# Hybrid layer stack: gated linear recurrence, feed-forward blocks and chunked RWKV

A Trainium2 kernel in Tile, and a series of changes to it. Each change is traced through the code, then its result is given.

The kernel takes 512 tokens of width 1024 through a gated linear recurrence (`lru`), feed-forward blocks (`ffn`) and an RWKV block (`rwkv`). Projections load weights by DMA, split them into high and low `F32R` parts, and `mm3` sums three matmuls into one of eight PSUM banks. Smaller jobs are Python generators in three lanes, which `background` advances between matmuls; this fixes the order in which instructions are traced. In `rwkv_chunks`, `step(n)` works on chunk n of group 0 and chunk n - 1 of group 1, on opposite 64-partition halves, while `prep_begin`, `prep_s` and `prep_t` make ready the next chunk. Waits follow from overlapping accesses of tiles in traced order, and some instructions are pinned by `tc.keep_in_program_order`.

## The inputs

The reference program's inputs, by name, type and shape:

~~~text
x: float32 [1, 512, 1024]
lru_norm: float32 [1, 1024]
lru_w_in: float32 [1, 1024, 2048]
lru_b_in: float32 [1, 2048]
lru_conv_w: float32 [1, 4, 1024]
lru_conv_b: float32 [1, 1024]
lru_gate_w: float32 [1, 2, 16, 64, 64]
lru_gate_b: float32 [1, 2, 16, 64]
lru_lambda: float32 [1, 1024]
lru_w_out: float32 [1, 1024, 1024]
lru_b_out: float32 [1, 1024]
rwkv_norm: float32 [1, 1024]
rwkv_mix: float32 [1, 6, 1024]
rwkv_w_rkv: float32 [1, 3, 1024, 1024]
rwkv_w0: float32 [1, 1024]
rwkv_w1: float32 [1, 1024, 64]
rwkv_w2: float32 [1, 64, 1024]
rwkv_a0: float32 [1, 1024]
rwkv_a1: float32 [1, 1024, 64]
rwkv_a2: float32 [1, 64, 1024]
rwkv_g1: float32 [1, 1024, 160]
rwkv_g2: float32 [1, 160, 1024]
rwkv_k_k: float32 [1, 1024]
rwkv_k_a: float32 [1, 1024]
rwkv_r_k: float32 [1, 16, 64]
rwkv_ln_w: float32 [1, 1024]
rwkv_ln_b: float32 [1, 1024]
rwkv_w_out: float32 [1, 1024, 1024]
ffn_norm: float32 [2, 1024]
ffn_w_up: float32 [2, 1024, 6144]
ffn_conv_w: float32 [2, 3, 3072]
ffn_conv_b: float32 [2, 3072]
ffn_w_down: float32 [2, 3072, 1024]
final_norm: float32 [1024]
~~~

## The kernel

This version passes the check below. Parts that the changes do not touch are left out, as marked.

~~~python
from contextlib import ExitStack
import concourse.bass as bass
import concourse.tile as tile
from concourse import mybir
from concourse.masks import make_identity
F32 = mybir.dt.float32
F32R = mybir.dt.float32r
AF = mybir.ActivationFunctionType
ALU = mybir.AluOpType
AX = mybir.AxisListType
PSUM = bass.MemoryType.PSUM
DRAM = bass.MemoryType.DRAM
P = 128
D = 1024
T = 512
KB = D // P
DFF = 3072
FB = DFF // P
C = 64
NC = T // C
EPS = 1e-6
GN_EPS = 64e-5
DECAY_C = 0.6065306597126334
N4 = 21
WARM2 = 4
WARM = 14
PARAMS = [
    [("lru_b_in", 16), ("lru_conv_w", 32), ("lru_conv_b", 8),
# ... lines 29 to 35 left out
class Kernel:
    def __init__(self, ctx, tc, I, out):
        self.ctx, self.tc, self.nc, self.I, self.out = ctx, tc, tc.nc, I, out
    def mm3(self, ps, w, x, start, stop):
        nc = self.nc
        wh, wl = w
        xh, xl = x
        nc.tensor.matmul(ps, wh, xh, start=start, stop=False)
        nc.tensor.matmul(ps, wh, xl, start=False, stop=False)
        nc.tensor.matmul(ps, wl, xh, start=False, stop=stop)
    def push(self, task, lane=0):
        self.tasks[lane].append(task)
    def background(self, n, lane=0):
        tasks = self.tasks[lane]
        self.due[lane] += n
        while self.due[lane] >= 1:
            self.due[lane] -= 1
            while tasks and next(tasks[0], None) is None:
                tasks.pop(0)
    def need(self, what):
        while what not in self.done:
            self.background(1)
    def drain(self):
        for lane, tasks in enumerate(self.tasks):
            while tasks:
                self.background(1, lane)
        self.due = [0, 0, 0]
    def bank(self, name="ps"):
        return self.psum.tile([P, 512], F32, tag="bank", name=name, bufs=8)
    def b4(self, dt, shape, name):
        return self.xsp.tile([P] + list(shape), dt, tag="b4", name=name, bufs=N4)
    def pair(self, name):
        t = self.b4(F32R, (2, T), name)
        return t[:, 0], t[:, 1]
    def split(self, src, hi, lo, dve=False):
        (self.nc.vector.tensor_copy if dve else self.nc.scalar.copy)(hi, src)
        self.nc.vector.tensor_tensor(lo, src, hi.bitcast(F32), ALU.subtract)
    def plan_weights(self):
        I = self.I
        plan = []
        def add(w, r0, c0, k=2):
            plan.append((w[r0 : r0 + k * P, c0 : c0 + D // k].rearrange("(k p) c -> p k c", p=P), k))
        def full(w, groups, rows=8):
            for g in groups:
# ... lines 80 to 112 left out
        self.n_load = self.n_split = self.n_used = 0
    def weights_load(self, upto):
        while self.n_load < min(upto, len(self.plan)):
            i = self.n_load
            src, k = self.plan[i]
            raw = self.b4(F32, (k, D // k), f"raw{i}")
            self.nc.sync.dma_start(raw, src)
            self.loaded[i] = raw
            self.n_load += 1
    def weights_split(self, upto):
        while self.n_split < min(upto, len(self.plan)):
            i = self.n_split
            self.weights_load(i + 1)
            raw = self.loaded.pop(i)
            k = self.plan[i][1]
            hi = self.b4(F32R, (k, D // k), f"wh{i}")
            lo = self.b4(F32R, (k, D // k), f"wl{i}")
            for j in range(k) if i == 0 else [slice(0, k)]:
                self.split(raw[:, j], hi[:, j], lo[:, j])
            self.splitted[i] = (hi, lo)
            self.n_split += 1
    def next_weights(self):
        i = self.n_used
        self.weights_load(i + 3)
        self.weights_split(i + 2)
        self.n_used += 1
        return self.splitted.pop(i)
    def project_gen(self, xs, evac, nob=4, kb=8, kc=2, join=2):
        pss = [self.bank(f"acc{o}") for o in range(nob)]
        n = kb // kc
        for cs in [[c] for c in range(n - join)] + [list(range(max(n - join, 0), n))]:
            ws = [self.next_weights() for _ in cs]
            for o in range(nob):
                for c, (wh, wl) in zip(cs, ws):
                    for k in range(kc):
                        kk = c * kc + k
                        self.mm3(pss[o], (wh[:, k, o * P : (o + 1) * P], wl[:, k, o * P : (o + 1) * P]),
                                 xs[kk], kk == 0, kk == kb - 1)
                        if k % 2:
                            if kk == kb - 1:
                                evac(o, pss[o])
                            last = o == nob - 1 and k == kc - 1 and c == cs[-1]
                            half = len(cs) == 2 and 2 * o + 2 == nob and k == kc - 1 and c == cs[-1]
                            yield c + 1 if last else c if half else 0
    def project(self, *args, after=None, rate=2, rate1=0, **kw):
        for c in self.project_gen(*args, **kw):
            self.background(rate)
            self.background(rate1, 1)
            if c and after:
                after(c - 1)
    def setup(self):
        self.tasks, self.due, self.done = ([], [], []), [0, 0, 0], set()
        nc, tc, ctx = self.nc, self.tc, self.ctx
        self.const = ctx.enter_context(tc.tile_pool(name="const", bufs=1))
        self.psum = ctx.enter_context(tc.tile_pool(name="psum", bufs=1, space=PSUM))
        self.xsp = ctx.enter_context(tc.tile_pool(name="xsp", bufs=1))
        dram = ctx.enter_context(tc.tile_pool(name="dram", bufs=1, space=DRAM))
        self.xd = dram.tile([P, KB, T], F32, name="xd")
        self.tgd = dram.tile([160, T], F32, name="tgd")
        c = self.const
        self.x = c.tile([P, KB, T], F32, name="x")
        self.ident = c.tile([P, P], F32, name="ident")
        make_identity(nc, self.ident)
        self.inv_d = c.tile([P, 1], F32, name="inv_d")
        nc.vector.memset(self.inv_d, 1.0 / D)
        self.mhalf = c.tile([P, 1], F32, name="mhalf")
        nc.scalar.mul(self.mhalf, self.inv_d, -0.5 * D)
        self.pv = c.tile([P, 4 * P], F32, name="pv")
# ... lines 181 to 186 left out
    def load_params(self):
        nc, I = self.nc, self.I
        raw = self.xsp.tile([P, 4, P], F32, tag="sq", name="pvraw", bufs=3)
# ... lines 190 to 206 left out
    def params_rest(self):
# ... lines 208 to 211 left out
        self.om = self.const.tile([P, 48], F32, name="om")
        self.oka = self.const.tile([P, 8], F32, name="oka")
        self.nkk = self.const.tile([P, 8], F32, name="nkk")
# ... lines 215 to 218 left out
    def vec(self, name, i, n=1):
        c = self.col[name] + i
        return self.pv[:, c : c + n]
    def norm_begin(self):
        self.sqacc = self.xsp.tile([P, T], F32, tag="sq", name="sqacc", bufs=3)
    def norm_block(self, cb, gain, room=None):
# ... lines 225 to 231 left out
        else:
            sq = self.xsp.tile([P, T], F32, tag="sq", name="sq", bufs=3)
# ... lines 234 to 236 left out
    def norm_end(self, rbs):
# ... lines 238 to 241 left out
        ms = self.xsp.tile([P, 4], F32, tag="ms", name="ms", bufs=2)
        nc.vector.tensor_scalar(ms, ps[:, :4], EPS, None, ALU.add)
        yield from self.inverse_root(ms, rbs)
    def inverse_root(self, ms, rbs):
        nc = self.nc
        rs = self.xsp.tile([P, 4], F32, tag="rs", name="rs", bufs=2)
# ... lines 248 to 252 left out
        rb = self.xsp.tile([P, T], F32, tag="sq", name="rb", bufs=3)
# ... lines 254 to 256 left out
    def load_x(self):
# ... lines 258 to 260 left out
        ln = self.const.tile([P, 8], F32, name="ln")
        lnr = self.xsp.tile([P, T], F32, tag="sq", name="lnr", bufs=3)[0:8, 0:P]
# ... lines 263 to 274 left out
        def warm(n):
            for i in range(n):
                nc.tensor.transpose(ps[:, i % 4 * P : i % 4 * P + P], self.ident, self.ident)
# ... lines 278 to 281 left out
        self.ssq = self.const.tile([P, 4, 4], F32, name="ssq4")
        xs = []
        def block(cb):
            ps = self.bank("xT")
            for b in range(4):
                nc.tensor.transpose(ps[:, b * P : (b + 1) * P], xin[cb // 2][:, b, cb % 2 * P : cb % 2 * P + P], self.ident)
            hi, lo = self.pair(f"xs{cb}")
            nc.scalar.mul(hi, ps, ln[:, cb : cb + 1])
            nc.vector.scalar_tensor_tensor(lo, ps, ln[:, cb : cb + 1], hi.bitcast(F32), ALU.mult, ALU.subtract)
            xs.append((hi, lo))
            (nc.scalar.copy if cb < 4 else nc.vector.tensor_copy)(self.x[:, cb, :], ps)
        def squares(i):
            for b in range(4):
                sq = self.xsp.tile([P, 256], F32, tag="sq", name="sqin", bufs=3)
                self.tc.keep_in_program_order(nc.scalar.activation(sq, xin[i][:, b, :], AF.Square, accum_out=self.ssq[:, b, i : i + 1]))
        return xs, block, squares, warm
    def lru(self):
        nc, tc, I = self.nc, self.tc, self.I
        xs, block, squares, warm = self.load_x()
        with tc.tile_pool(name="lru", bufs=1) as pool:
            def t(tag, bufs, dt=F32, n=T):
                return pool.tile([P, n], dt, tag=tag, name=tag, bufs=bufs)
            block(0)
            self.weights_split(1)
            warm(WARM2)
            block(1)
            def blocks():
                for cb in range(2, KB):
                    block(cb)
                    yield 1
            gh = pool.tile([P, 2, 8, P], F32R, name="gh")
            gl = pool.tile([P, 2, 8, P], F32R, name="gl")
            nsp, sp, hsp, cb2, nb = (pool.tile([P, 8], F32, name=n) for n in ("nsp8", "sp8", "hsp8", "cb2", "nb"))
            graws = []
            def gate_weights():
                lam = self.vec("lru_lambda", 0, 8)
                y, s, s2 = (pool.tile([P, 8], F32, name=n) for n in ("spy", "sps", "sps2"))
                nc.scalar.activation(y, lam, AF.Abs)
                nc.scalar.activation(y, y, AF.Exp, scale=-1.0)
                nc.vector.tensor_scalar(s, y, 2.0, None, ALU.add)
                nc.vector.reciprocal(s, s)
                nc.vector.tensor_tensor(s, s, y, ALU.mult)
                nc.vector.tensor_tensor(s2, s, s, ALU.mult)
                nc.vector.memset(sp, 1.0 / 17)
                yield 1
                for j in range(7, -1, -1):
                    nc.vector.tensor_tensor(sp, sp, s2, ALU.mult)
                    nc.vector.tensor_scalar(sp, sp, 1.0 / (2 * j + 1), None, ALU.add)
                yield 1
                nc.vector.tensor_tensor(sp, sp, s, ALU.mult)
                nc.vector.tensor_scalar(sp, sp, 16.0, None, ALU.mult)
                nc.vector.tensor_scalar(s, lam, -8.0, 0.0, ALU.mult, ALU.max)
                nc.vector.tensor_tensor(sp, sp, s, ALU.add)
                nc.vector.tensor_scalar(nsp, sp, -1.0, None, ALU.mult)
                nc.vector.tensor_scalar(hsp, sp, 0.5, None, ALU.mult)
                bu = self.vec("lru_b_in", 8, 8)
                nc.vector.tensor_tensor(cb2, self.vec("lru_conv_w", 0, 8), self.vec("lru_conv_w", 8, 8), ALU.add)
                for j in range(2, 4):
                    nc.vector.tensor_tensor(cb2, cb2, self.vec("lru_conv_w", 8 * j, 8), ALU.add)
                nc.vector.tensor_tensor(cb2, cb2, bu, ALU.mult)
                nc.vector.tensor_tensor(cb2, cb2, self.vec("lru_conv_b", 0, 8), ALU.add)
                nc.vector.tensor_scalar(nb, bu, -1.0, None, ALU.mult)
                yield 1
                yield from self.params_rest()
                for g in range(2):
                    graws.append(self.b4(F32, (8, P), "graw"))
                    nc.gpsimd.memset(graws[g], 0.0)
                    for e in range(2):
                        src = I["lru_gate_w"][0, g].rearrange("(b e) c d -> e c b d", e=2)[e]
                        nc.sync.dma_start(graws[g][e * 64 : (e + 1) * 64, :, e * 64 : (e + 1) * 64], src)
                    yield 1
                for g in range(2):
                    self.split(graws[g], gh[:, g], gl[:, g])
                    yield 1
            st, us, rbs, root = {}, {}, [], []
            def first(c):
                if c < 2:
                    squares(2 * c)
                    squares(2 * c + 1)
                    if c == 1:
                        self.params_group(0)
                        self.push(gate_weights())
                        ms = self.xsp.tile([P, 4], F32, tag="ms", name="ms", bufs=2)
# ... lines 365 to 368 left out
                elif c == 2:
                    next(root[0])
            def take(b, ps):
                u = us[b] = t("u", 4, n=T + 3)
                nc.vector.tensor_copy(u[:, 0:3], nb[:, b : b + 1].to_broadcast([P, 3]))
                nc.vector.tensor_tensor(u[:, 3:], ps, rbs[0], ALU.mult)
            def gates(b):
                u = us.pop(b)
                xr = t("xr", 3)
                cw = lambda j: self.vec("lru_conv_w", j * 8 + b)
                nc.vector.tensor_scalar(xr, u[:, 0:T], cw(0), cb2[:, b : b + 1], ALU.mult, ALU.add)
                for j in range(1, 4):
                    nc.vector.scalar_tensor_tensor(xr, u[:, j : j + T], cw(j), xr, ALU.mult, ALU.add)
                yield 1
                xh, xl = t("xrs", 4, F32R), t("xrs", 4, F32R)
                self.split(xr, xh, xl)
                yield 1
                pr, pi = self.bank("pr"), self.bank("pi")
                self.mm3(pr, (gh[:, 0, b, :], gl[:, 0, b, :]), (xh, xl), True, True)
                yield 1
                self.mm3(pi, (gh[:, 1, b, :], gl[:, 1, b, :]), (xh, xl), True, True)
                yield 1
                r, i, th = t("r", 4), t("i", 9), t("th", 4)
                nc.scalar.activation(r, pr, AF.Sigmoid, bias=self.vec("lru_gate_b", b))
                nc.scalar.activation(i, pi, AF.Sigmoid, bias=self.vec("lru_gate_b", 8 + b))
                yield 1
                nc.scalar.activation(th, r, AF.Tanh, scale=hsp[:, b : b + 1])
                nc.vector.tensor_tensor(i, i, xr, ALU.mult)
                st[b] = (r, i, th)
                yield 1
            def recur(bs):
                for b in bs:
                    nc.scalar.activation(st[b][2], st[b][2], AF.Sqrt)
                    nc.vector.tensor_tensor(st[b][1], st[b][1], st[b][2], ALU.mult)
                    yield 1
                for b in bs:
                    r, i, th = st[b]
                    nc.scalar.activation(r, r, AF.Exp, scale=nsp[:, b : b + 1])
                    nc.vector.scalar_tensor_tensor(i, r, 1.0, i, ALU.add, ALU.mult)
                    nc.vector.tensor_tensor_scan(i, r, i, 0.0, ALU.mult, ALU.add)
                    yield 1
# ... lines 410 to 414 left out
            def gated(bs):
# ... lines 416 to 418 left out
                for b in bs:
# ... lines 420 to 423 left out
                    else:
                        ox = pool.tile([P, 2, T], F32R, tag="out", name="out", bufs=4)
                        oh, ol = ox[:, 0], ox[:, 1]
                    self.split(hs, oh, ol)
                    outs[b] = (oh, ol)
                    yield 1
            self.push(blocks())
            for g in range(2):
                self.project(xs, lambda o, ps: take(g * 4 + o, ps), after=None if g else first, rate=1.2, join=2 if g else 1)
                for b in range(4):
                    self.push(gates(g * 4 + b))
                self.push(recur(range(g * 4, g * 4 + 4)))
            for g in range(2):
                self.project(xs, lambda o, ps: branch(g * 4 + o, ps), rate=1.9)
                self.push(gated(range(g * 4, g * 4 + 4)))
            xs2 = {}
            self.norm_begin()
# ... lines 441 to 447 left out
    def ffn(self, l, xs, finish, after=None):
        nc, tc = self.nc, self.tc
        last = l == 1
        with tc.tile_pool(name=f"ffn{l}", bufs=1) as pool:
            def t(tag, bufs, dt=F32, n=T):
                return pool.tile([P, n], dt, tag=tag, name=tag, bufs=bufs)
            rbs, norm = [], []
            gpads = [pool.tile([P, T + 2], F32, name=f"gpad{i}") for i in range(2)]
# ... lines 456 to 458 left out
            if last:
                xtok = pool.tile([P, 4, D], F32, name="xtok")
# ... lines 461 to 476 left out
            def gate_up(third):
                hid = []
                for sub in range(2):
# ... lines 480 to 491 left out
                    def up(o, ps):
# ... lines 493 to 497 left out
                        else:
                            hx = pool.tile([P, 2, T], F32R, tag="hid", name="hid", bufs=12)
# ... lines 500 to 550 left out
    def lora_weights(self):
        nc, I = self.nc, self.I
        self.lora = {}
        def rows(name):
            return I[name][0].rearrange("(k p) c -> p k c", p=P)
        def scaled(t, raw, vec, i, n):
            v = vec[:, i * 8 : i * 8 + 8].unsqueeze(2).to_broadcast([P, KB, n])
            nc.vector.tensor_tensor(t, raw, v, ALU.mult)
# ... lines 559 to 590 left out
    def rwkv(self):
        nc, tc = self.nc, self.tc
        x = self.x
        with tc.tile_pool(name="rbig", bufs=1) as big:
            PC = big.tile([P, KB, NC], F32, name="PC")
            selk = big.tile([P, KB, 32], F32, name="selk")
            early = [big.tile([P, 2, 2, T], F32R, tag=f"LT{i}", name=f"early{i}", bufs=1) for i in range(2)]
            again = lambda name, *shape, dt=F32: big.tile([P] + list(shape), dt, tag=name, name=name, bufs=1)
            self.LT, self.big = lambda i: again(f"LT{i}", 32, C), big
            with tc.tile_pool(name="rl", bufs=1) as pool:
                AR, BK = ([again(f"{part}{i}", 4, 4, 4 * C) for i in range(2)] for part in ("AR", "BK"))
                mk, mr = self.rwkv_lora_k(pool, AR, BK, early)
            LTs = {}
            with tc.tile_pool(name="rk", bufs=1) as pool:
                mv = self.rwkv_krv(pool, mk, mr, AR, BK, PC, selk, LTs)
            with tc.tile_pool(name="rch", bufs=1) as pool:
                return self.rwkv_chunks(pool, mv, AR, BK, PC, selk, LTs, again)
    def mix(self, i, cb, at=None, late=False, dve=(False, False)):
        nc, h = self.nc, self.x
        mt = self.xsp.tile([P, T], F32, tag="sq", name="mt", bufs=3)
# ... lines 611 to 626 left out
    def inner(t, b):
        return t[b // 4][:, b % 4, :, C : 3 * C].rearrange("p c (q t) -> p c q t", t=C)
    @staticmethod
    def outer(t, b):
        return t[b // 4][:, b % 4].rearrange("p c (q t) -> p c q t", t=C)[:, :, 0::3, :]
    @staticmethod
    def bytok(t):
        return t.rearrange("p (c q t) -> p c q t", q=2, t=C)
    def rwkv_lora(self, xs):
        nc = self.nc
        self.drain()
        L = self.lora
# ... lines 639 to 641 left out
        norm = self.norm_end(rbs)
        def first(*keys):
            for key in keys:
                ps[key] = self.bank("l" + key)
# ... lines 646 to 661 left out
    def rwkv_lora_k(self, pool, AR, BK, early):
        nc, I = self.nc, self.I
        (ps, rb), mk = self.first, self.mk
        def shifted(cur, old, name):
            f = pool.tile([P, T], F32, tag="lf", name=name, bufs=2)
            g = pool.tile([P, T + 1], F32, tag="lo", name=name, bufs=1)
# ... lines 668 to 672 left out
        tw, ta = pool.tile([P, T], F32R, name="tw"), pool.tile([P, T], F32R, name="ta")
# ... lines 674 to 681 left out
        def gate():
# ... lines 683 to 686 left out
            f2 = pool.tile([P, T], F32, tag="lf", name="lf2", bufs=2)[0:64]
            f3 = pool.tile([P, T + 1], F32, tag="lo", name="lf3", bufs=1)[0:32]
# ... lines 689 to 695 left out
        def second():
            keep = pool.tile([P, 2, C], F32, name="keep")
# ... lines 698 to 712 left out
            for b in range(KB):
# ... lines 714 to 720 left out
                sg = pool.tile([P, T], F32, tag="sg", name="sg", bufs=2)
# ... lines 722 to 738 left out
    def rwkv_krv(self, pool, mk, mr, AR, BK, PC, selk, LTs):
        nc = self.nc
        def t(tag, bufs):
            return pool.tile([P, T], F32, tag=tag, name=tag, bufs=bufs)
        sel = pool.tile([P, 4, 40], F32, name="sel")
        n8 = pool.tile([P, 4, 40], F32, name="n8")
# ... lines 745 to 755 left out
        for j in range(4):
            nc.tensor.transpose(psb[0:40, j * P : (j + 1) * P], sel[:, j, :], self.ident)
        back = self.b4(F32R, (4 * P,), "back")[0:40]
        nc.scalar.copy(back, psb[0:40, :])
        ppads = [pool.tile([P, NC, C + 1], F32, name=f"ppad{i}") for i in range(2)]
        for pp in ppads:
            nc.vector.memset(pp[:, :, 0:1], 1.0)
        bytok = self.bytok
        def prepare(g):
            ssq = self.bank("ssq")
            sqs = []
            for j in range(4):
                b = g * 4 + j
                pad = ppads[b % 2]
                pp = pad.rearrange("p (c q) t -> p c q t", q=2)
                Lc, rr, a, ko = self.inner(AR, b), self.outer(AR, b), self.inner(BK, b), self.outer(BK, b)
                sq, pinv, fac, kp = t("tmp", 2), t("pinv", 2), t("fac", 1), t("kp", 1)
                nc.scalar.activation(bytok(pinv), Lc, AF.Exp, scale=DECAY_C)
                nc.scalar.activation(bytok(sq), ko, AF.Square, scale=self.vec("rwkv_k_k", b))
                nc.scalar.activation(bytok(fac), a, AF.Identity, bias=self.oka[:, b : b + 1], scale=self.vec("rwkv_k_a", b))
                nc.scalar.activation(pp[:, :, :, 1:], Lc, AF.Exp, scale=-DECAY_C)
                yield 1
                sqs.append(sq)
                for i in (j - 1, j) if j % 2 else ():
                    nc.tensor.matmul(ssq[32 * i : 32 * i + 32, :], sel[:, 0, 0:32], sqs[i], start=True, stop=True, tile_position=(0, 32 * i))
                nc.vector.tensor_tensor(bytok(kp), ko, bytok(pinv), ALU.mult)
                nc.vector.scalar_tensor_tensor(a, a, self.vec("rwkv_k_k", b), bytok(kp), ALU.mult, ALU.mult)
                yield 1
                (nc.vector.tensor_copy if g else nc.scalar.copy)(rr, pp[:, :, :, 1:])
                self.done.add(("r", b))
                nc.vector.tensor_tensor(Lc, ko, pp[:, :, :, 0:C], ALU.mult)
                nc.vector.tensor_tensor(ko, bytok(kp), bytok(fac), ALU.mult)
                nc.scalar.copy(PC[:, b, :], pad[:, :, C])
                yield 1
            ss = t("tmp", 2)
            nc.scalar.copy(ss, ssq)
            yield 1
            pt = self.bank("sst")
            for c in range(4):
                nc.tensor.transpose(pt[:, c * P : (c + 1) * P], ss[:, c * P : (c + 1) * P], self.ident)
            pv = pt.rearrange("p (c j w) -> p c j w", c=4, w=32)[:, :, :, 0:2]
            nc.vector.tensor_scalar(n8[:, :, 0:8].rearrange("p c (j e) -> p c j e", e=2), pv, 1e-24, None, ALU.max)
            for part in (32, 0):
                nc.vector.reciprocal(n8[:, :, part : part + 8], n8[:, :, 0:8])
            yield 1
            pr = self.bank("rec")
            for c in range(4):
                nc.tensor.transpose(pr[0:40, c * P : (c + 1) * P], n8[:, c, :], self.ident)
            rec = self.b4(F32R, (T,), "rec")[0:40]
            nc.scalar.copy(rec, pr[0:40])
            nc.vector.tensor_tensor(rec[32:40], pr[32:40], rec[32:40].bitcast(F32), ALU.subtract)
            yield 1
            for j in range(4):
                b = g * 4 + j
                Lc = self.inner(AR, b)
                pb = self.bank("knb")
                nc.tensor.matmul(pb, back[:, j * P : (j + 1) * P], rec, start=True, stop=True)
                nc.vector.scalar_tensor_tensor(Lc, Lc, self.nkk[:, b : b + 1], bytok(pb), ALU.mult, ALU.mult)
                if j == 3:
                    self.done.add(("prepare", g))
                if j % 2:
                    yield 1
        def ev_r(b, ps):
            self.need(("r", b))
            rr = self.outer(AR, b)
            nc.vector.tensor_tensor(rr, bytok(ps), rr, ALU.mult)
        def trail(i, out, first):
            gen = self.mixes(i, out)
            return lambda c: [next(gen, None) for _ in range(first if c == 0 else 2)]
# ... lines 825 to 833 left out
        return mv
    def project_tokens(self, xs, evac):
        nc = self.nc
        pss = [self.bank(f"acc{o}").rearrange("p (e n) -> p e n", e=2) for o in range(2)]
# ... lines 838 to 852 left out
    def solve(self, H, AR, BK, LTs):
# ... lines 854 to 857 left out
        O = self.b4(F32, (32, 32), "O")
        if H:
            v = self.big.tile([P, 2, 32, 32], F32, tag="LT1", name="DA", bufs=1)
# ... lines 861 to 882 left out
        if not H:
            A = self.b4(F32, (32, 32), "A")
        nc.vector.transpose(A, D0.rearrange("p u t -> p t u"))
        tmp = D0.rearrange("p u t -> p (u t)")
        X = self.b4(F32, (32, 32), "X")
# ... lines 888 to 896 left out
        LT = LTs[H] = self.LT(H)
        nc.vector.transpose(LT[:, :, 0:32].rearrange("p u t -> p t u"), X)
        xn = self.b4(F32, (32, 32), "XN")
        nc.vector.transpose(xn.rearrange("p u s -> p s u"), X.rearrange("p t s -> p s t"))
        yield 1
        for q in range(2):
            hi = slice(q * 64 + 32, q * 64 + 64)
            nc.scalar.copy(LT[hi, :, 32:64], LT[hi, :, 0:32])
            nc.gpsimd.memset(LT[hi, :, 0:32], 0.0)
        yield 1
        m1 = self.b4(F32, (32, 32), "M1")
        lo = [slice(q * 64, q * 64 + 32) for q in range(2)]
        hi = [slice(q * 64 + 32, q * 64 + 64) for q in range(2)]
        bank = lambda name: self.bank(name).rearrange("p (u s) -> p u s", s=32)
        for g in range(2):
            us = slice(g * 16, g * 16 + 16)
            pvs = [bank("m1p") for _ in range(2)]
            for u in range(16):
# ... lines 915 to 922 left out
        for g in range(2):
# ... lines 924 to 931 left out
            for q in range(2):
                nc.scalar.copy(LT[lo[q], us, 32:64], pvs[q][lo[q]])
            yield 1
    def rwkv_chunks(self, pool, mv, AR, BK, PC, selk, LTs, again):
        nc, tc, I = self.nc, self.tc, self.I
        V = self.x.rearrange("p k t -> p (k t)").rearrange("p (c n) -> p c n", c=4)
        half = lambda i: slice(i * 64, i * 64 + 64)
        rts = pool.tile([P, 4, C], F32, name="rts")
        e1 = pool.tile([P, 2, 2, C], F32, name="e1")
        decay = pool.tile([P, KB, 2, NC], F32, name="decay")
        for h in range(2):
            for e in range(2):
                nc.scalar.copy(decay[half(e), :, h, :], PC[half(h)])
        lnws = []
        four = lambda ps: ps.rearrange("p (i t) -> p i t", t=P)
        masks = pool.tile([P, 3, 2, C], F32, name="masks")
        nc.gpsimd.memset(masks, 1.0)
        for q in range(3):
            for e in range(2):
                for z in range(2):
                    if e == z == 1 - q % 2:
                        continue
                    m = masks[half(e), q, z, :]
                    nc.gpsimd.affine_select(m, m, [[1, C]], ALU.is_gt if z != q % 2 else ALU.is_ge, 0.0, base=0, channel_multiplier=-1)
        sets, ytok = {}, {}
        bons = [pool.tile([P, 4, 8], F32, name=f"bon{i}") for i in range(2)]
        def tokens(g):
            n = g * 256
            return self.project_tokens(mv, lambda e, ps: nc.scalar.copy(V[:, 2 * e : 2 * e + 2, n : n + 256], ps))
        def load_lnw(H):
            t = pool.tile([P, 8, C], F32, tag="lnw", name="lnw", bufs=1)
            nc.sync.dma_start(t.rearrange("p b i -> p (b i)"), I["rwkv_ln_w"][0, H * 512 : H * 512 + 512].unsqueeze(0).to_broadcast([P, 512]))
            lnws.append(t)
        def groups(n):
            out = []
            for g in range(2):
                m = n - g
                if 0 <= m < 2 * NC:
                    H, c = m // NC, m % NC
                    out.append((g, slice(2 * g, 2 * g + 2), H, c, c // 2, c % 2))
            return out
        def prep_begin(n):
            W, tu = self.b4(F32, (2, 4, P), "W"), self.b4(F32, (2, 4 * P), "tu")
            sets[n] = (W, *(tu[:, i].rearrange("p (i t) -> p i t", t=P) for i in range(2)))
            for g, bs, H, c, c2, q in groups(n):
                if c == 0:
                    nc.gpsimd.memset(tu[half(1 - q), 1, bs.start * P : bs.stop * P], 0.0)
        def prep_s(n):
            gs = groups(n)
            W = sets[n][0]
            pss = [four(self.bank("s")) for _ in range(2)]
            for i in range(2):
                for part in range(3):
                    for g, bs, H, c, c2, q in gs:
                        for h in range(2):
                            b, z = 2 * g + i, 1 - q if part else q
                            row = slice(q * P + z * C, q * P + z * C + C)
                            col = (slice(0, P), half(q), half(1 - q))[part]
                            w = self.ident[half(h), half(h)] if part == 2 else BK[H][half(h), b, c2, row]
                            nc.tensor.matmul(pss[h][half(z), b, col], w, AR[H][half(h), b, c2, q * P + col.start : q * P + col.stop],
                                             start=True, stop=True, tile_position=(h * 64, z * 64))
            q0, g0, k = gs[0][5], gs[0][0], len(gs)
            mask = masks[:, q0 : q0 + k].rearrange("p q z t -> p q (z t)").unsqueeze(2).to_broadcast([P, k, 2, P])
            two = lambda t: t[:, 2 * g0 : 2 * (g0 + k)].rearrange("p (g i) t -> p g i t", i=2)
            for h in range(2):
                nc.vector.tensor_tensor(two(W[:, h]), two(pss[h]), mask, ALU.mult)
        def prep_t(n):
            gs = groups(n)
            W, tok, uv = sets[n]
            pt = four(self.bank("tr"))
            for g, bs, H, c, c2, q in gs:
                for i in range(2 * g, 2 * g + 2):
                    nc.tensor.transpose(pt[:, i, :], BK[H][:, i, c2, q * P : (q + 1) * P], self.ident)
            bs = slice(gs[0][1].start, gs[-1][1].stop)
            nc.scalar.copy(tok[:, bs], pt[:, bs])
            for g, bs, H, c, c2, q in gs:
                bh = half(1 - q)
                nc.scalar.copy(rts[bh, bs], AR[H][half(q), bs, c2, q * P + q * C : q * P + (q + 1) * C])
                n0 = H * 512 + g * 256
                v = V[half(q), c2, n0 : n0 + 256].rearrange("p (i t) -> p i t", t=P)
                nc.scalar.copy(uv[half(q), bs], v)
        def fill(i):
            for lane in range(3):
                self.background(self.fills[lane][i], lane)
        def step(n, between):
            gs = groups(n)
            W, tok, uv = sets.pop(n)
            more = n < 2 * NC
            heads = [(i, h, G) for i in range(2) for h in range(2) for G in gs]
            late = [(i, h, G) for i in range(2) for h in range(2) for G in gs[::-1]]
            chained = lambda first, ins: ins if first else tc.keep_in_program_order(ins)
            by_head = lambda ps: ps[:, 0:256].rearrange("p (i h t) -> p i h t", h=2, t=C)
            flat = lambda t: t.rearrange("p i h t -> p i (h t)")
            pe = by_head(self.bank("pe"))
            for n_, (i, h, (g, bs, H, c, c2, q)) in enumerate(late):
                bh = half(1 - q)
                chained(n_ == 0, nc.tensor.matmul(pe[bh, i, h], W[:, h, 2 * g + i, bh], uv[:, 2 * g + i, half(h)], start=True, stop=True,
                                                  tile_position=(0, 64 - q * 64)))
            of = slice(0, P) if len(gs) == 2 else half(1 - gs[0][5])
            nc.scalar.copy(e1[of], pe[of])
            if more:
                prep_begin(n + 1)
                prep_s(n + 1)
            if n == NC + 1:
                between()
            fill(0)
            live = [x for x in late if x[2][3] < NC - 1]
            if live:
                pd = by_head(self.bank("pd"))
            for i, h, (g, bs, H, c, c2, q) in live:
                kh, bh = half(q), half(1 - q)
                if c:
                    nc.tensor.matmul(pd[kh, i, h], self.ident[bh, bh], uv[bh, 2 * g + i, half(h)], start=i + h == 0, stop=False,
                                     tile_position=(64 - q * 64, q * 64))
            pu, py = by_head(self.bank("pu")), by_head(self.bank("py"))
            for i, h, (g, bs, H, c, c2, q) in heads:
                kh, bh, b = half(q), half(1 - q), 2 * g + i
                nc.tensor.matmul(pu[bh, i, h], LTs[H][bh, c2 * 8 + b * 2 + h, :], e1[bh, i, h], start=True, stop=True,
                                 tile_position=(64 - q * 64, 64 - q * 64))
                r = rts[bh, b] if h == q else AR[H][bh, b, c2, q * P + q * C : q * P + q * C + C]
                tc.keep_in_program_order(nc.tensor.matmul(py[kh, i, h], r, uv[bh, b, half(h)], start=i + h == 0, stop=False,
                                                          tile_position=(64 - q * 64, q * 64)))
            for g, bs, H, c, c2, q in gs:
                bh = half(1 - q)
                nc.scalar.copy(uv[bh, bs], flat(pu[bh]))
            if more:
                prep_t(n + 1)
            fill(1)
            for n_, (i, h, (g, bs, H, c, c2, q)) in enumerate(live):
                b = 2 * g + i
                chained(n_ == 0, nc.tensor.matmul(pd[half(q), i, h], tok[:, b, half(h)], uv[:, b, half(h)], start=c + i + h == 0, stop=i + h == 2,
                                                  tile_position=(0, q * 64)))
            for g, bs, H, c, c2, q in gs:
                if c < NC - 1:
                    kh = half(q)
                    w = decay[:, H * 4 + 2 * g : H * 4 + 2 * g + 2, :, c : c + 1].to_broadcast([P, 2, 2, C])
                    Sn = sets[n + 1][2][kh, bs].rearrange("p i (h t) -> p i h t", h=2)
                    nc.vector.tensor_tensor(Sn, pd[kh], w[kh], ALU.mult)
            for n_, (i, h, (g, bs, H, c, c2, q)) in enumerate(late):
                kh, b = half(q), 2 * g + i
                chained(n_ == 0 and not live,
                        nc.tensor.matmul(py[kh, i, h], W[:, h, b, kh], uv[:, b, half(h)], start=False, stop=i + h == 2, tile_position=(0, q * 64)))
            for g, bs, H, c, c2, q in gs:
                if g == 0 and q == 0:
                    ytok[H, c2] = pool.tile([P, 4, P], F32, tag="ytok", name="ytok", bufs=3)
                nc.scalar.copy(ytok[H, c2][half(q), bs], flat(py[half(q)]))
            between()
            fill(2)
        def tail(H, c2):
            y = ytok[H, c2].rearrange("p b (h i) -> p (b h) i", h=2)
            wide = lambda ap: ap.unsqueeze(2).to_broadcast([P, 8, C])
            sm = lambda name: self.xsp.tile([P, 8, C], F32, tag="sq", name=name, bufs=3)
            mu, var = (pool.tile([P, 8], F32, tag=k, name=k, bufs=2) for k in ("mu", "var"))
# ... lines 1085 to 1111 left out
        def bonus(H):
            pn = self.bank("bon")
            prs = []
            for i in range(4):
                b = H * 4 + i
                pr = self.xsp.tile([P, T], F32, tag="sq", name="pr", bufs=3)
                nc.vector.tensor_tensor(self.bytok(pr), self.outer(AR, b), self.outer(BK, b), ALU.mult)
                prs.append(pr)
                yield 1
                for j in (i - 1, i) if i % 2 else ():
                    nc.tensor.matmul(pn[32 * j : 32 * j + 32, :], selk[:, H * 4 + j, :], prs[j], start=True, stop=True, tile_position=(0, 32 * j))
            bt = self.xsp.tile([P, T], F32, tag="sq", name="bt", bufs=3)
            nc.scalar.copy(bt, pn)
            yield 1
            pt = self.bank("bont")
            for c in range(4):
                nc.tensor.transpose(pt[:, c * P : (c + 1) * P], bt[:, c * P : (c + 1) * P], self.ident)
            nc.scalar.copy(bons[H].rearrange("p c (j e) -> p c j e", e=2), pt.rearrange("p (c j w) -> p c j w", c=4, w=32)[:, :, :, 0:2])
            self.done.add(("bonus", H))
            yield 1
        def gate_weights():
            tg, tg2, w, w2 = (self.b4(F32, (n,), "g2raw") for n in (T, T, D, D))
            nc.sync.dma_start(tg, self.tgd[0:P, :])
            nc.sync.dma_start(w, I["rwkv_g2"][0, 0:P])
            for e in range(3):
                r = slice(e * 32, e * 32 + 32)
                nc.sync.dma_start(tg2[r], self.tgd[P:160, :])
                nc.sync.dma_start(w2[r], I["rwkv_g2"][0, P:160])
            for _ in range(6):
                yield 1
            tgs = self.pair("tgs")
            self.split(tg, *tgs)
            yield 1
            ts, ws = self.b4(F32R, (T,), "tgs2")[0:96], self.b4(F32R, (D,), "g2s")[0:96]
            for t, raw, r in ((ts, tg2, slice(32, 64)), (ws, w2, slice(64, 96))):
                nc.scalar.copy(t, raw[0:96])
                nc.vector.tensor_tensor(t[r], raw[r], t[r].bitcast(F32), ALU.subtract)
            yield 1
            wp = self.b4(F32R, (D,), "g2h"), self.b4(F32R, (D,), "g2l")
            self.split(w, *wp)
            g2.extend([tgs, ts, wp, ws])
            yield 1
# ... lines 1154 to 1160 left out
        def gate_mul(b, ps):
            yb = self.xsp.tile([P, T], F32, tag="sq", name="yg", bufs=3)
# ... lines 1163 to 1167 left out
        def first_half():
# ... lines 1169 to 1171 left out
            nc.sync.dma_start(xr, self.xd)
            xs = [ys[b] for b in range(4)]
            def ev(b, ps):
                nc.vector.tensor_tensor(xr[:, b, :], xr[:, b, :], ps, ALU.add)
            for g in range(4):
                yield from self.project_gen(xs, lambda o, ps: ev(g * 2 + o, ps), 2, 4, 4)
        N = 2 * NC
        load_lnw(0)
        for g in range(2):
            if g:
                self.push(self.solve(1, AR, BK, LTs), 2)
            for i, _ in enumerate(tokens(g)):
                self.background(0.5)
                self.background(0.8, 2)
                if g == 0 and i == 8:
                    self.need(("prepare", 0))
                    prep_begin(0)
                    prep_s(0)
        prep_t(0)
        for g in range(2, 4):
            self.push(tokens(g), 1)
        while self.tasks[0]:
            self.background(2.2)
            self.background(0.6, 1)
            self.background(0, 2)
        self.push(bonus(0))
        self.push(gate_weights())
        self.push(bonus(1))
        self.fills = ((1.2, 1.1, 0.2), (1.0, 0.9, 1.9), (1.3, 1.8, 2.0))
        tails = []
        def trail():
            for t in list(tails):
                if next(t) == 2:
                    tails.remove(t)
        for n in range(N + 1):
            while n == NC - 1 and self.tasks[1]:
                self.background(1, 1)
            if n == NC:
                self.drain()
                self.fills = ((2.9, 0.5, 2.3), (0.8, 0, 1.3), (0, 0, 0))
            if n == NC + 1:
                load_lnw(1)
            step(n, trail)
            m = n - 1
            if m > 0 and m % 2:
                tails.append(tail(m // NC, m % NC // 2))
                next(tails[-1])
            if n == NC + 1:
                self.push(first_half(), 1)
        trail()
        gp = [gate_mm(b) for b in range(4, 8)]
# ... lines 1223 to 1231 left out
        def fin(b, ps):
            nc.vector.tensor_tensor(self.x[:, b, :], xr[:, b, :], ps, ALU.add)
            xs[b] = self.norm_block(b, self.vec("ffn_norm", 8 + b))
# ... lines 1235 to 1238 left out
    def run(self):
# ... lines 1240 to 1256 left out
        def finish(b, n, xt, pool):
            if not fgs:
                fgs.append(pool.tile([P, D], F32, name="fg"))
                nc.gpsimd.dma_start(fgs[0], self.I["final_norm"].unsqueeze(0).to_broadcast([P, D]))
                fgs.append(pool.tile([P, 4, 6], F32, name="fss"))
# ... lines 1262 to 1264 left out
            sq = self.xsp.tile([P, T], F32, tag="sq", name="fsq", bufs=3)
# ... lines 1266 to 1286 left out
def hybrid_kernel(tc, I, out):
    with ExitStack() as ctx:
        Kernel(ctx, tc, I, out).run()
_INS = ["x", "lru_norm", "lru_w_in", "lru_b_in", "lru_conv_w", "lru_conv_b", "lru_gate_w", "lru_gate_b", "lru_lambda",
# ... lines 1291 to 1293 left out
def kernel(**inputs):
# ... lines 1295 to 1299 left out
    for name in _INS:
        a = _np.ascontiguousarray(inputs[name])
        arrays[f"in_{name}_dram"] = a
        aps[name] = nc.dram_tensor(f"in_{name}_dram", a.shape, mybir.dt.from_np(a.dtype), kind="ExternalInput").ap()
    out = nc.dram_tensor("out_0_dram", (1, T, D), F32, kind="ExternalOutput").ap()
# ... lines 1305 to 1309 left out
~~~

## The check

Each version is built for the chip and then run in the instruction-level simulator with its race detector on. The run must end, and the outputs must be finite and agree with the reference within bounds. A version can fail by a data race (a PSUM bank conflict among them), a semaphore race, a deadlock, NaN or inf, wrong values, a read of memory that it has not written, or a refusal by the build. The simulator fills memory that was never written with NaN and refuses most reads of bytes that still belong to an earlier tile. Tile gives a tile its slot at its first write; tiles of one tag take their slots in the order in which the code first writes them, while other ready work may be reordered; a deadlock over slots is found when the kernel is built.

## Change 1, to the kernel above

~~~diff
--- before.py
+++ after.py
@@ -936,6 +936,7 @@
         nc, tc, I = self.nc, self.tc, self.I
         V = self.x.rearrange("p k t -> p (k t)").rearrange("p (c n) -> p c n", c=4)
         half = lambda i: slice(i * 64, i * 64 + 64)
+        svs = [pool.tile([P, 4, 2, C], F32, name=f"sv{i}") for i in range(2)]
         rts = pool.tile([P, 4, C], F32, name="rts")
         e1 = pool.tile([P, 2, 2, C], F32, name="e1")
         decay = pool.tile([P, KB, 2, NC], F32, name="decay")
@@ -971,11 +972,11 @@
                     out.append((g, slice(2 * g, 2 * g + 2), H, c, c // 2, c % 2))
             return out
         def prep_begin(n):
-            W, tu = self.b4(F32, (2, 4, P), "W"), self.b4(F32, (2, 4 * P), "tu")
-            sets[n] = (W, *(tu[:, i].rearrange("p (i t) -> p i t", t=P) for i in range(2)))
+            W, tu = self.b4(F32, (2, 4, P), "W"), self.b4(F32, (2, 4, P), "tu")
+            sets[n] = (W, tu[:, 0], tu[:, 1])
             for g, bs, H, c, c2, q in groups(n):
                 if c == 0:
-                    nc.gpsimd.memset(tu[half(1 - q), 1, bs.start * P : bs.stop * P], 0.0)
+                    nc.gpsimd.memset(svs[n % 2][half(1 - q), bs], 0.0)
         def prep_s(n):
             gs = groups(n)
             W = sets[n][0]
@@ -1010,12 +1011,14 @@
                 n0 = H * 512 + g * 256
                 v = V[half(q), c2, n0 : n0 + 256].rearrange("p (i t) -> p i t", t=P)
                 nc.scalar.copy(uv[half(q), bs], v)
+                nc.vector.tensor_copy(svs[n % 2][half(q), bs].rearrange("p i h t -> p i (h t)"), v)
         def fill(i):
             for lane in range(3):
                 self.background(self.fills[lane][i], lane)
         def step(n, between):
             gs = groups(n)
             W, tok, uv = sets.pop(n)
+            sv = svs[n % 2]
             more = n < 2 * NC
             heads = [(i, h, G) for i in range(2) for h in range(2) for G in gs]
             late = [(i, h, G) for i in range(2) for h in range(2) for G in gs[::-1]]
@@ -1025,7 +1028,7 @@
             pe = by_head(self.bank("pe"))
             for n_, (i, h, (g, bs, H, c, c2, q)) in enumerate(late):
                 bh = half(1 - q)
-                chained(n_ == 0, nc.tensor.matmul(pe[bh, i, h], W[:, h, 2 * g + i, bh], uv[:, 2 * g + i, half(h)], start=True, stop=True,
+                chained(n_ == 0, nc.tensor.matmul(pe[bh, i, h], W[:, h, 2 * g + i, bh], sv[:, 2 * g + i, h], start=True, stop=True,
                                                   tile_position=(0, 64 - q * 64)))
             of = slice(0, P) if len(gs) == 2 else half(1 - gs[0][5])
             nc.scalar.copy(e1[of], pe[of])
@@ -1035,21 +1038,13 @@
             if n == NC + 1:
                 between()
             fill(0)
-            live = [x for x in late if x[2][3] < NC - 1]
-            if live:
-                pd = by_head(self.bank("pd"))
-            for i, h, (g, bs, H, c, c2, q) in live:
-                kh, bh = half(q), half(1 - q)
-                if c:
-                    nc.tensor.matmul(pd[kh, i, h], self.ident[bh, bh], uv[bh, 2 * g + i, half(h)], start=i + h == 0, stop=False,
-                                     tile_position=(64 - q * 64, q * 64))
             pu, py = by_head(self.bank("pu")), by_head(self.bank("py"))
             for i, h, (g, bs, H, c, c2, q) in heads:
                 kh, bh, b = half(q), half(1 - q), 2 * g + i
                 nc.tensor.matmul(pu[bh, i, h], LTs[H][bh, c2 * 8 + b * 2 + h, :], e1[bh, i, h], start=True, stop=True,
                                  tile_position=(64 - q * 64, 64 - q * 64))
                 r = rts[bh, b] if h == q else AR[H][bh, b, c2, q * P + q * C : q * P + q * C + C]
-                tc.keep_in_program_order(nc.tensor.matmul(py[kh, i, h], r, uv[bh, b, half(h)], start=i + h == 0, stop=False,
+                tc.keep_in_program_order(nc.tensor.matmul(py[kh, i, h], r, sv[bh, b, h], start=i + h == 0, stop=False,
                                                           tile_position=(64 - q * 64, q * 64)))
             for g, bs, H, c, c2, q in gs:
                 bh = half(1 - q)
@@ -1057,19 +1052,27 @@
             if more:
                 prep_t(n + 1)
             fill(1)
-            for n_, (i, h, (g, bs, H, c, c2, q)) in enumerate(live):
-                b = 2 * g + i
-                chained(n_ == 0, nc.tensor.matmul(pd[half(q), i, h], tok[:, b, half(h)], uv[:, b, half(h)], start=c + i + h == 0, stop=i + h == 2,
-                                                  tile_position=(0, q * 64)))
-            for g, bs, H, c, c2, q in gs:
-                if c < NC - 1:
-                    kh = half(q)
+            if any(c < NC - 1 for g, bs, H, c, c2, q in gs):
+                pd = by_head(self.bank("pd"))
+                live = [x for x in late if x[2][3] < NC - 1]
+                for n_, (i, h, (g, bs, H, c, c2, q)) in enumerate(live):
+                    b = 2 * g + i
+                    chained(n_ == 0, nc.tensor.matmul(pd[half(1 - q), i, h], tok[:, b, half(h)], uv[:, b, half(h)], start=True, stop=True,
+                                                      tile_position=(0, 64 - q * 64)))
+                for g, bs, H, c, c2, q in gs:
+                    if c == NC - 1:
+                        continue
+                    kh, bh = half(q), half(1 - q)
+                    Sn = svs[1 - n % 2][kh, bs]
                     w = decay[:, H * 4 + 2 * g : H * 4 + 2 * g + 2, :, c : c + 1].to_broadcast([P, 2, 2, C])
-                    Sn = sets[n + 1][2][kh, bs].rearrange("p i (h t) -> p i h t", h=2)
-                    nc.vector.tensor_tensor(Sn, pd[kh], w[kh], ALU.mult)
+                    if c:
+                        nc.vector.tensor_tensor(Sn, pd[bh], sv[bh, bs], ALU.add)
+                        nc.vector.tensor_tensor(Sn, Sn, w[kh], ALU.mult)
+                    else:
+                        nc.vector.tensor_tensor(Sn, pd[bh], w[bh], ALU.mult)
             for n_, (i, h, (g, bs, H, c, c2, q)) in enumerate(late):
                 kh, b = half(q), 2 * g + i
-                chained(n_ == 0 and not live,
+                chained(n_ == 0 and not any(c < NC - 1 for _, _, _, c, _, _ in gs),
                         nc.tensor.matmul(py[kh, i, h], W[:, h, b, kh], uv[:, b, half(h)], start=False, stop=i + h == 2, tile_position=(0, q * 64)))
             for g, bs, H, c, c2, q in gs:
                 if g == 0 and q == 0:
~~~

The change keeps the recurrent state in two alternating `svs` tiles instead of `uv`, and adds the old state on the vector engine rather than through an identity matmul into `pd`. Two things are to be checked: whether `Sn` lies in the buffer and partition half that the next `step` reads as state, and whether `pd[bh]`, `sv[bh, bs]` and `w` belong to the same heads and rows.

A group with chunk parity `q` in step n has parity 1 - q in step n + 1. `Sn` is `svs[1 - n % 2][kh, bs]`, with `kh` at `half(q)`. Step n + 1 picks that tile as `sv`, and its own `bh` is `half(q)` again. `prep_t(n + 1)` puts v in the other half, and the `memset` runs only where `c == 0`, for a group that wrote no `Sn` one step earlier. So all 128 rows that `pe` reads are written.

The position `(0, 64 - q * 64)` places the product in rows `half(1 - q)`, which is `bh`, where `sv[bh, bs]` holds the old state by block, head and channel. Two live groups have opposite `q` and share no row of `pd`. `decay[half(e), :, h, :]` receives `PC[half(h)]` for both `e`, so `w[kh]` equals `w[bh]`.

At `c == 0` the old state is zero, so leaving out the add changes nothing. Elsewhere the next state is old plus product, times decay, as the identity matmul gave it.

Verdict: it passes the check.

Result: the version passed the check.

## Change 2, on top of change 1

~~~diff
--- before.py
+++ after.py
@@ -763,7 +763,6 @@
         bytok = self.bytok
         def prepare(g):
             ssq = self.bank("ssq")
-            sqs = []
             for j in range(4):
                 b = g * 4 + j
                 pad = ppads[b % 2]
@@ -775,9 +774,7 @@
                 nc.scalar.activation(bytok(fac), a, AF.Identity, bias=self.oka[:, b : b + 1], scale=self.vec("rwkv_k_a", b))
                 nc.scalar.activation(pp[:, :, :, 1:], Lc, AF.Exp, scale=-DECAY_C)
                 yield 1
-                sqs.append(sq)
-                for i in (j - 1, j) if j % 2 else ():
-                    nc.tensor.matmul(ssq[32 * i : 32 * i + 32, :], sel[:, 0, 0:32], sqs[i], start=True, stop=True, tile_position=(0, 32 * i))
+                nc.tensor.matmul(ssq[0:8, :], sel[:, j, 0:8], sq, start=j == 0, stop=j == 3)
                 nc.vector.tensor_tensor(bytok(kp), ko, bytok(pinv), ALU.mult)
                 nc.vector.scalar_tensor_tensor(a, a, self.vec("rwkv_k_k", b), bytok(kp), ALU.mult, ALU.mult)
                 yield 1
@@ -787,14 +784,14 @@
                 nc.vector.tensor_tensor(ko, bytok(kp), bytok(fac), ALU.mult)
                 nc.scalar.copy(PC[:, b, :], pad[:, :, C])
                 yield 1
-            ss = t("tmp", 2)
-            nc.scalar.copy(ss, ssq)
+            ss = t("tmp", 2)[0:8]
+            nc.scalar.copy(ss, ssq[0:8])
             yield 1
             pt = self.bank("sst")
             for c in range(4):
-                nc.tensor.transpose(pt[:, c * P : (c + 1) * P], ss[:, c * P : (c + 1) * P], self.ident)
-            pv = pt.rearrange("p (c j w) -> p c j w", c=4, w=32)[:, :, :, 0:2]
-            nc.vector.tensor_scalar(n8[:, :, 0:8].rearrange("p c (j e) -> p c j e", e=2), pv, 1e-24, None, ALU.max)
+                nc.tensor.transpose(pt[:, c * 8 : c * 8 + 8], ss[:, c * P : (c + 1) * P], self.ident[0:8, 0:8])
+            pv = pt[:, 0:32].rearrange("p (c h) -> p c h", h=8)
+            nc.vector.tensor_scalar(n8[:, :, 0:8], pv, 1e-24, None, ALU.max)
             for part in (32, 0):
                 nc.vector.reciprocal(n8[:, :, part : part + 8], n8[:, :, 0:8])
             yield 1
~~~

The change accumulates the four blocks' sums of squares into `ssq[0:8]` through `sel[:, j, 0:8]`, and transposes only those eight rows. Two things are to be checked: whether `sel[:, j, 0:8]` sends block `j`'s two heads to rows of their own and adds zero to the others, and whether the columns of `pt` reach `n8` in the head order that `back` expects.

`back` is the transpose of `sel[:, j, :]`, and `pb` multiplies it by `rec`, whose rows 0 to 7 follow the `(j e)` order of `n8`. In the version it starts from, `pb` gives each half e of block j its own head's reciprocal. So `sel[:, j, 0:8]` is nonzero only at column 2j + e, with equal weight for every j. As stationary operand, the same slice sums half e of `sq` into row 2j + e and adds zero to the other six rows. `ssq` keeps its bank across the yields, so only the `start=True` at j = 0 clears accumulation bits there, and the next three matmuls add (the Trainium skill, "PSUM — Partial Sum Buffer").

Each transpose turns an 8 by 128 piece of `ss` into `pt[:, c * 8 : c * 8 + 8]`, using an 8 by 8 identity. Four of them fill columns 0 to 31, exactly what `pv` reads. The view `(c h)` with h=8 sends row 2j + e to `n8[:, c, 2j + e]`, where the `(j e)` view also put it.

Verdict: it passes the check.

Result: the version passed the check.

## Change 3, on top of change 2

~~~diff
--- before.py
+++ after.py
@@ -763,6 +763,7 @@
         bytok = self.bytok
         def prepare(g):
             ssq = self.bank("ssq")
+            sqs = []
             for j in range(4):
                 b = g * 4 + j
                 pad = ppads[b % 2]
@@ -774,7 +775,9 @@
                 nc.scalar.activation(bytok(fac), a, AF.Identity, bias=self.oka[:, b : b + 1], scale=self.vec("rwkv_k_a", b))
                 nc.scalar.activation(pp[:, :, :, 1:], Lc, AF.Exp, scale=-DECAY_C)
                 yield 1
-                nc.tensor.matmul(ssq[0:8, :], sel[:, j, 0:8], sq, start=j == 0, stop=j == 3)
+                sqs.append(sq)
+                for i in (j - 1, j) if j % 2 else ():
+                    nc.tensor.matmul(ssq[32 * i : 32 * i + 32, :], sel[:, 0, 0:32], sqs[i], start=True, stop=True, tile_position=(0, 32 * i))
                 nc.vector.tensor_tensor(bytok(kp), ko, bytok(pinv), ALU.mult)
                 nc.vector.scalar_tensor_tensor(a, a, self.vec("rwkv_k_k", b), bytok(kp), ALU.mult, ALU.mult)
                 yield 1
@@ -947,8 +950,6 @@
         for q in range(3):
             for e in range(2):
                 for z in range(2):
-                    if e == z == 1 - q % 2:
-                        continue
                     m = masks[half(e), q, z, :]
                     nc.gpsimd.affine_select(m, m, [[1, C]], ALU.is_gt if z != q % 2 else ALU.is_ge, 0.0, base=0, channel_multiplier=-1)
         sets, ytok = {}, {}
~~~

The change returns the sums of squares to 32-row matmuls with `sel[:, 0, 0:32]`, keeps the eight-row read into `ss`, and applies `affine_select` to every block of `masks`. Two things are to be checked: whether `ssq[0:8]` holds all eight heads' sums in `n8`'s order, and whether the `masks` block with `e == z == 1 - q % 2` leaves the `self.ident` matmul's values in `W` whole.

The matmul for block i writes `ssq[32 * i : 32 * i + 32, :]` through `sel[:, 0, 0:32]`, so its two head sums land in rows 32i and 32i + 1. `ss` takes `ssq[0:8]`: rows 0 and 1 are block 0's heads. Rows 2 to 7 are zero, because `back` selects block 0's rows of `rec` with the same `sel` entries and must not mix in other heads. The sums from row 32 on are never read.

Columns 2 to 7 of `n8` become 1e-24 and their reciprocals 1e24, so `pb` scales `Lc` of blocks 1 to 3 by 1e24. `Lc` is a view of `AR`, which `solve` receives; it moves `D0` into `A` and reuses that memory as `tmp` for the triangular inverse. A product of two entries scaled in this way carries 1e48, past fp32's 3.4e38, and leaves infinities in `D0`.

The mask is a second fault: `is_gt` zeroes the identity block on and below its diagonal. That error is finite and first matters in `step(1)`, because the state is zero at `c == 0`, while `step(0)` already reads `LTs[0]`.

Verdict: it produces NaN or inf.

Result: the version produced NaN or inf.

~~~text
NonfiniteError: D0_4963 has 2880 nonfinite elements, 37.5%
~~~
